# A change to a kernel

A Trainium2 kernel in Tile. Each change is traced through the code before it is run; then its result is given, and at the end why.

## The inputs

From the reference program:

~~~python
D_MODEL = 2048
BATCH = 1
SEQ = 256
DEPTH = 2
HEAD_DIM = 128
N_HEADS_A = 8
N_HEADS_B = 8
Q_BLOCK = 128
MOBA_BLOCK = 256
MOBA_TOPK = 3
MOBA_Q_CHUNK = 64
N_BUCKETS = 32
MAX_DISTANCE = 128
MLA_HEADS = 16
MLA_Q_RANK = 512
MLA_KV_RANK = 512
MLA_NOPE = 128
MLA_ROPE = 64
MLA_V = 128
ROPE_THETA = 10000.0
D_FF = -(-8 * D_MODEL // (3 * 256)) * 256
DEEPNORM_ALPHA = (2 * DEPTH) ** 0.25
DEEPNORM_BETA = (8 * DEPTH) ** -0.25
N_EVEN = (DEPTH + 1) // 2
N_ODD = DEPTH // 2
DA = N_HEADS_A * HEAD_DIM
DB = N_HEADS_B * HEAD_DIM
AB_SPLITS = (DA, 2 * DA, 3 * DA, 3 * DA + N_HEADS_A,
             3 * DA + N_HEADS_A + DB, 3 * DA + N_HEADS_A + 2 * DB)
AB_IN = 3 * DA + N_HEADS_A + 3 * DB
AB_OUT = DA + DB
MLA_IN = MLA_Q_RANK + MLA_KV_RANK + MLA_ROPE
kernel_name = "fox_moba_mla_deepnorm_hybrid"
_drawn_inputs = setup_inputs
def setup_inputs(seed: int = 0) -> dict:
    key = jax.random.key(seed)
    ks = jax.random.split(key, 16)
    f32 = jnp.float32
    def w(k, shape, fan_in, gain=1.0):
        return jax.random.normal(k, shape, f32) * (gain * fan_in ** -0.5)
    x = jax.random.normal(ks[0], (BATCH, SEQ, D_MODEL), f32)
    ab_w_in = w(ks[1], (N_EVEN, D_MODEL, AB_IN), D_MODEL)
    ab_forget_bias = 3.0 + 0.1 * jax.random.normal(ks[2], (N_EVEN, N_HEADS_A), f32)
    ab_w_out = w(ks[3], (N_EVEN, AB_OUT, D_MODEL), AB_OUT, DEEPNORM_BETA)
    rel_bias = 0.2 * jax.random.normal(ks[4], (N_BUCKETS, N_HEADS_B), f32)
    mla_w_in = w(ks[5], (N_ODD, D_MODEL, MLA_IN), D_MODEL)
    mla_q_norm = 1.0 + 0.02 * jax.random.normal(ks[6], (N_ODD, MLA_Q_RANK), f32)
    mla_kv_norm = 1.0 + 0.02 * jax.random.normal(ks[7], (N_ODD, MLA_KV_RANK), f32)
    mla_w_uq = w(ks[8], (N_ODD, MLA_Q_RANK, MLA_HEADS * (MLA_NOPE + MLA_ROPE)), MLA_Q_RANK)
    mla_w_ukv = w(ks[9], (N_ODD, MLA_KV_RANK, MLA_HEADS * (MLA_NOPE + MLA_V)), MLA_KV_RANK)
    mla_w_out = w(ks[10], (N_ODD, MLA_HEADS * MLA_V, D_MODEL), MLA_HEADS * MLA_V, DEEPNORM_BETA)
    ffn_w_gate = w(ks[11], (DEPTH, D_MODEL, D_FF), D_MODEL)
    ffn_w_up = w(ks[12], (DEPTH, D_MODEL, D_FF), D_MODEL)
    ffn_w_down = w(ks[13], (DEPTH, D_FF, D_MODEL), D_FF, DEEPNORM_BETA)
    ln_g = 1.0 + 0.02 * jax.random.normal(ks[14], (DEPTH, 2, D_MODEL), f32)
    ln_b = 0.02 * jax.random.normal(ks[15], (DEPTH, 2, D_MODEL), f32)
    return {"x": x, "ab_w_in": ab_w_in, "ab_forget_bias": ab_forget_bias,
            "ab_w_out": ab_w_out, "rel_bias": rel_bias, "mla_w_in": mla_w_in,
            "mla_q_norm": mla_q_norm, "mla_kv_norm": mla_kv_norm, "mla_w_uq": mla_w_uq,
            "mla_w_ukv": mla_w_ukv, "mla_w_out": mla_w_out, "ffn_w_gate": ffn_w_gate,
            "ffn_w_up": ffn_w_up, "ffn_w_down": ffn_w_down, "ln_g": ln_g, "ln_b": ln_b}
def setup_inputs(seed=0):
    import zlib
    import numpy as np
    out = dict(_drawn_inputs(seed))
    spreads = {}
    factors = {'ab_forget_bias': 64.0, 'rel_bias': 6.364, 'mla_q_norm': 8.0, 'mla_kv_norm': 8.0}
    for name, (base, spread) in spreads.items():
        noise = np.random.default_rng([zlib.crc32(name.encode()), seed]).standard_normal(out[name].shape)
        drawn = base * np.exp(spread * noise) if base else spread * noise
        out[name] = __import__('jax').numpy.asarray(drawn.astype(out[name].dtype))
    for name, factor in factors.items():
        out[name] = (out[name] * factor).astype(out[name].dtype)
    return out
~~~

## The kernel

This version passes the check below. Parts that the changes do not touch are left out, as marked.

~~~python
import math
from contextlib import ExitStack
import concourse.bass as bass
import concourse.tile as tile
from concourse import mybir
from concourse.masks import make_identity
from concourse._compat import with_exitstack
F32 = mybir.dt.float32
F32R = mybir.dt.float32r
AF = mybir.ActivationFunctionType
ALU = mybir.AluOpType
P = 128
S = 256
D = 2048
DFF = 5632
ALPHA = 4 ** 0.25
BIG = 1.0e30
HPMAX = 1040
NRAW = 5
NW = 9
LEAD = 5
GAPS = (2, 2, 2)
QA, KA, VA, FA, QB, KB, VB = 0, 1024, 2048, 3072, 3080, 4104, 5128
C_R1, C_UU, C_MA, C_COS, C_SIN, C_OH, C_N = 0, 256, 512, 768, 896, 1024, 1280
class Chunk:
    def __init__(self, name, xs, kslots, subs, src, tags=("mm",)):
        self.name = name
        self.xs = xs
        self.kslots = kslots
        self.subs = subs
        self.src = src
        self.tags = tags
        self.nh = len(kslots) // 2
        self.n = sum(n for n, _ in subs) if subs else 0
        self.ps = {}
        self.done = None
@with_exitstack
def trunk_kernel(ctx: ExitStack, tc: tile.TileContext, x, ab_w_in, b_f, ab_w_out,
# ... lines 39 to 41 left out
    PSUM = bass.MemoryType.PSUM
    const = ctx.enter_context(tc.tile_pool(name="const", bufs=1))
    feed = ctx.enter_context(tc.tile_pool(name="feed", bufs=1))
    psum = ctx.enter_context(tc.tile_pool(name="psum", bufs=1, space=PSUM))
    dram = ctx.enter_context(tc.tile_pool(name="dram", bufs=1, space=bass.MemoryType.DRAM))
    ctx.enter_context(tc.manual_schedule())
    XH = const.tile([P, 16, S], F32R, name="XH")
    XL = const.tile([P, 16, S], F32R, name="XL")
    YH = const.tile([P, 16, S], F32R, name="YH")
    YL = const.tile([P, 16, S], F32R, name="YL")
    ident = const.tile([P, P], F32, name="ident")
    R1 = const.tile([P, 256], F32R, name="R1")
    UU = const.tile([P, 256], F32, name="UU")
    MA = const.tile([P, 256], F32, name="MA")
    COS = const.tile([P, 2, 64], F32, name="COS")
    SIN = const.tile([P, 2, 64], F32, name="SIN")
    LFH = const.tile([P, 2, 8], F32R, name="LFH")
    LFL = const.tile([P, 2, 8], F32, name="LFL")
    neghalf = const.tile([P, 1], F32, name="neghalf")
    xs_d = dram.tile([S, D], F32, name="xs_d")
    t_d = dram.tile([8, P, 384], F32, name="t_d")
    make_identity(nc, ident)
    nc.gpsimd.memset(neghalf, -0.5)
    cnt = [0]
    def uid(s):
        cnt[0] += 1
        return f"{s}{cnt[0]}"
    def ptile(tag):
        return psum.tile([P, 512], F32, name=uid(tag), tag=tag,
                         bufs={"mm": 4, "att": 2, "tp": 2}[tag])
    def hilo(hi, lo, src):
        nc.scalar.activation(hi, src, AF.Copy)
        nc.vector.tensor_tensor(lo, src, hi.bitcast(F32), op=ALU.subtract)
    def mm3(o, lh, ll, rh, rl, start, stop):
        nc.tensor.matmul(o, lh, rh, start=start, stop=False)
        nc.tensor.matmul(o, lh, rl, start=False, stop=False)
        nc.tensor.matmul(o, ll, rh, start=False, stop=stop)
    visits = []
    chunks = {}
    def add_chunk(name, xs, kslots, srcs, tags=None):
        subs = []
        o = 0
        for n in srcs[0]:
            subs.append((n, o))
            o += n
        c = Chunk(name, xs, kslots, subs, srcs[1], tags or ("mm",) * len(subs))
        c.n = o
        chunks[name] = c
        return c
    def kmajor(c, hs=None):
        for h in (range(c.nh) if hs is None else hs):
            visits.append((c, h, (0, 1)))
    def lead_end(c):
        kmajor(c, range(c.nh - LEAD))
        for t in (0, 1):
            for h in range(c.nh - LEAD, c.nh):
                visits.append((c, h, (t,)))
    def lead_begin(c):
        for t in (0, 1):
            for h in range(LEAD):
                visits.append((c, h, (t,)))
        kmajor(c, range(LEAD, c.nh))
    def rows(w, k0, cols):
        return [(o, n, w[k0:k0 + 256, c0:c0 + n].rearrange("(k p) c -> p k c", p=P))
                for o, n, c0 in cols]
    K16 = list(range(16))
    w0 = ab_w_in[0]
    for g in range(4):
        q0, k0, v0 = ((QA, KA, VA) if g < 2 else (QB, KB, VB))
        h4 = (g % 2) * 4
        if g == 0:
            c = add_chunk("v0", "X", K16, ([260, 260], lambda h: rows(
                w0, h * 256, [(0, 512, VA), (512, 8, FA)])), ("mm", "att"))
        else:
            c = add_chunk(f"v{g}", "X", K16, ([512], lambda h, a=v0 + h4 * P: rows(
                w0, h * 256, [(0, 512, a)])))
        kmajor(c)
        for u in range(2):
# ... lines 120 to 122 left out
            kmajor(c)
    def w_out_part(pre, w):
        cs = [add_chunk(f"{pre}{c}", "Y", K16, ([512], lambda h, c=c: rows(
            w, h * 256, [(0, 512, c * 512)]))) for c in range(4)]
# ... lines 127 to 132 left out
    GROUPS = ((0, 1, 2), (3, 4, 5, 6), (7, 8, 9, 10))
# ... lines 134 to 177 left out
    for i, (c, h, toks) in enumerate(visits):
        if (c.name, h) not in pid:
            pid[c.name, h] = len(pieces)
            pieces.append((c, h))
        last_use[c.name, h] = i
    raws, wts = {}, {}
    def feed_dma(j):
        if j >= len(pieces):
            return
        c, h = pieces[j]
        r = feed.tile([P, HPMAX], F32, name=uid("raw"), tag="raw", bufs=NRAW)
        v = r[:, :2 * c.n].rearrange("p (k c) -> p k c", k=2)
        for o, n, src in c.src(h):
            nc.sync.dma_start(v[:, :, o:o + n], src)
        raws[j] = r
    use_pool = set()
    def feed_split(j):
        if j >= len(pieces):
            return
        c, h = pieces[j]
        r = raws.pop(j)
        wh = feed.tile([P, HPMAX], F32R, name=uid("wh"), tag="wh", bufs=NW)
        wl = feed.tile([P, HPMAX], F32R, name=uid("wl"), tag="wl", bufs=NW)
        n = 2 * c.n
        nc.scalar.activation(wh[:, :n], r[:, :n], AF.Copy)
        eng = nc.gpsimd if j in use_pool else nc.vector
        eng.tensor_tensor(wl[:, :n], r[:, :n], wh[:, :n].bitcast(F32), op=ALU.subtract)
        wts[j] = (wh[:, :n].rearrange("p (k c) -> p k c", k=2),
                  wl[:, :n].rearrange("p (k c) -> p k c", k=2))
    fs = {}
    def feed_more(lim):
        while fs["nsp"] < min(lim, len(pieces)):
            feed_split(fs["nsp"])
            fs["nsp"] += 1
            while fs["nd"] < len(pieces) and fs["nd"] - fs["nsp"] < NRAW:
                feed_dma(fs["nd"])
                fs["nd"] += 1
    def emit_visit(i):
        c, h, toks = visits[i]
        j = pid[c.name, h]
        wh, wl = wts[j]
        ah, al = (XH, XL) if c.xs == "X" else (YH, YL)
        for t in toks:
            if t not in c.ps:
                c.ps[t] = [ptile(tag) for tag in c.tags]
        for kk in range(2):
            slot = c.kslots[2 * h + kk]
            for t in toks:
                ts_ = slice(t * P, (t + 1) * P)
                for si, (n, o) in enumerate(c.subs):
                    mm3(c.ps[t][si][:, :n], ah[:, slot, ts_], al[:, slot, ts_],
                        wh[:, kk, o:o + n], wl[:, kk, o:o + n],
                        start=(h == 0 and kk == 0), stop=(h == c.nh - 1 and kk == 1))
    chains = []
    early, late = [], []
    def flush(fns):
        todo, fns[:] = list(fns), []
        for fn in todo:
            fn()
    head_state = {}
    def run_chains(i, cap, depth):
        left = dict(cap)
        for ch in list(chains):
            if i < ch["ready"]:
                continue
            prev = head_state.get(ch["head"] - depth, 99)
            if prev < ch["stage"] + 2:
                continue
            fn, res, gap = ch["fns"][ch["stage"]]
            if left[res] == 0:
                continue
            left[res] -= 1
            fn()
            ch["stage"] += 1
            ch["ready"] = i + gap
            last = ch["stage"] == len(ch["fns"])
            head_state[ch["head"]] = 99 if last else ch["stage"]
            if last:
                chains.remove(ch)
    def add_chain(head, fns, ready):
        chains.append({"head": head, "fns": fns, "stage": 0, "ready": ready})
        head_state[head] = 0
    after = {}
    def at(key, fn):
        after.setdefault(key, []).append(fn)
    hold = {}
    pools = {}
    def open_pool(nm):
        es = ExitStack()
        pools[nm] = (es, es.enter_context(tc.tile_pool(name=uid(nm), bufs=1)))
        return pools[nm][1]
    def close_pool(nm):
        pools.pop(nm)[0].close()
    def transposes(srcs):
        tp = ptile("tp")
        for i, s_ in enumerate(srcs):
            nc.tensor.transpose(tp[:, i * P:(i + 1) * P], s_, ident)
        return tp
    def softmax_stage(pool, bufs, head, sp, mask_t, st):
        pt = pool.tile([P, 384], F32, name=uid("P"), tag="P", bufs=bufs)
        sm = pool.tile([P, 8], F32, name=uid("sm"), tag="sm", bufs=bufs)
        for q, (a, b) in enumerate(((0, 128), (128, 384))):
            m = mask_t[:, 128:256] if q == 0 else mask_t
            nc.vector.tensor_tensor_reduce(
                out=pt[:, a:b], in0=sp[:, a:b], in1=m, scale=1.0, scalar=-3.0e38,
                op0=ALU.add, op1=ALU.max, accum_out=sm[:, q:q + 1])
        nc.vector.tensor_scalar(sm[:, 2:4], sm[:, 0:2], -1.0, None, op0=ALU.mult)
        def norm():
            nc.vector.reciprocal(sm[:, 6:8], sm[:, 4:6])
            for q, (a, b) in enumerate(((0, 128), (128, 384))):
                nc.vector.tensor_scalar(pt[:, a:b], pt[:, a:b], sm[:, 6 + q:7 + q], None,
                                        op0=ALU.mult)
        def exps():
            for q, (a, b) in enumerate(((0, 128), (128, 384))):
                nc.scalar.activation(pt[:, a:b], pt[:, a:b], AF.Exp, bias=sm[:, 2 + q:3 + q],
                                     accum_out=sm[:, 4 + q:5 + q])
            early.append(norm)
        late.append(exps)
        st["P"] = pt
    def make_head(pool, bufs, slot, srcs, mask_fn, vget, extra=None, pre=None):
        st = {}
        def s0():
            tp = transposes(srcs())
            qh = pool.tile([P, 512], F32R, name=uid("qkh"), tag="qkh", bufs=bufs)
            ql = pool.tile([P, 512], F32R, name=uid("qkl"), tag="qkl", bufs=bufs)
            hilo(qh, ql, tp)
            st["qk"] = (qh, ql)
            if pre is not None:
                pre(st)
        def s1():
            qh, ql = st["qk"]
            sp = ptile("att")
            for q, (a, b) in enumerate(((0, 128), (128, 384))):
                n = b - a
                qs = slice(q * P, (q + 1) * P)
                mm3(sp[:, a:b], qh[:, qs], ql[:, qs], qh[:, 256:256 + n], ql[:, 256:256 + n],
                    True, extra is None)
                if extra is not None:
                    extra(st, sp, q, a, b)
            softmax_stage(pool, bufs, slot, sp, mask_fn(), st)
        def s2():
            pt = st["P"]
            tp = transposes([pt[:, i * P:(i + 1) * P] for i in range(3)])
            ph = pool.tile([P, 384], F32R, name=uid("ph"), tag="ph", bufs=bufs)
            pl = pool.tile([P, 384], F32R, name=uid("pl"), tag="pl", bufs=bufs)
            hilo(ph, pl, tp[:, :384])
            st["PT"] = (ph, pl)
        def s3():
            ph, pl = st["PT"]
            yp = ptile("att")
            v0h, v0l = vget(0)
            v1h, v1l = vget(1)
            mm3(yp[:, 0:256], v0h, v0l, ph[:, 0:256], pl[:, 0:256], True, False)
            mm3(yp[:, 128:256], v1h, v1l, ph[:, 256:384], pl[:, 256:384], False, True)
            hilo(YH[:, slot, :], YL[:, slot, :], yp[:, :256])
        return [(s0, "tp", GAPS[0]), (s1, "att", GAPS[1]), (s2, "tp", GAPS[2]),
                (s3, "att", 1)]
    apool = open_pool("ab")
    T = {}
    vt = {}
    ZL = apool.tile([P, 2, 8], F32, name="ZL")
    BF = apool.tile([P, 8], F32, name="BF")
    def load_consts():
        ctile = feed.tile([P, HPMAX], F32, name="ctile", tag="raw", bufs=NRAW)
        oh = apool.tile([P, 256], F32, name="oh", tag="T", bufs=2)[:32, :]
        rb = apool.tile([32, 8], F32, name="rb")
        nc.sync.dma_start(ctile[:, :256], cst[:, C_R1:C_R1 + 256])
        nc.sync.dma_start(UU, cst[:, C_UU:C_UU + 256])
        nc.sync.dma_start(MA, cst[:, C_MA:C_MA + 256])
        nc.sync.dma_start(COS, cst[:, C_COS:C_COS + 128].rearrange("p (t c) -> p t c", t=2))
        nc.sync.dma_start(SIN, cst[:, C_SIN:C_SIN + 128].rearrange("p (t c) -> p t c", t=2))
        nc.sync.dma_start(oh, cst[:32, C_OH:C_OH + 256])
        nc.sync.dma_start(rb, rel_bias)
        nc.gpsimd.tensor_copy(R1, ctile[:, :256])
        return oh, rb
    def toeplitz_prep(oh, rb):
        fp = ptile("tp")
        nc.tensor.matmul(fp[:8, :256], rb, oh, start=True, stop=True)
        fr = apool.tile([P, 384], F32, name="fr", tag="P", bufs=2)[:8, :]
        nc.gpsimd.memset(fr[:, 256:384], -BIG)
        nc.scalar.activation(fr[:, :256], fp[:8, :256], AF.Copy)
        nc.sync.dma_start(t_d, fr.unsqueeze(1).broadcast_to([8, P, 384]))
    def load_T(hb):
        tt = apool.tile([P, 256], F32, name=uid("T"), tag="T", bufs=2)
        nc.sync.dma_start(tt, bass.AP(tensor=t_d.tensor, offset=t_d.offset + hb * P * 384 + 127,
                                      ap=[[383, P], [1, 256]]))
        T[hb] = tt
    def log_forget(ps):
        w = apool.tile([P, 6, 16], F32, name="lfw")
        z, e, s_, s2, pp, az = (w[:, i, :] for i in range(6))
# ... lines 368 to 372 left out
        nc.vector.tensor_scalar(s_, e, 2.0, None, op0=ALU.add)
        nc.vector.reciprocal(s_, s_)
        nc.vector.tensor_tensor(s_, e, s_, op=ALU.mult)
        nc.vector.tensor_tensor(s2, s_, s_, op=ALU.mult)
        nc.vector.tensor_scalar(pp, s2, 1.0 / 17.0, None, op0=ALU.mult)
        for k in (15, 13, 11, 9, 7, 5, 3):
            nc.vector.scalar_tensor_tensor(pp, pp, 1.0 / k, s2, op0=ALU.add, op1=ALU.mult)
        nc.vector.scalar_tensor_tensor(pp, pp, 1.0, s_, op0=ALU.add, op1=ALU.mult)
        nc.vector.tensor_scalar(pp, pp, 2.0, None, op0=ALU.mult)
        lf = ZL.rearrange("p t h -> p (t h)")
        nc.vector.scalar_tensor_tensor(lf, z, 0.0, pp, op0=ALU.min, op1=ALU.subtract)
        hilo(LFH, LFL, ZL)
    def v_evac(g, c):
        def done(t):
            if t == 0:
                vt[g] = (apool.tile([P, 2, 512], F32R, name=uid("vh"), tag="vh", bufs=2),
                         apool.tile([P, 2, 512], F32R, name=uid("vl"), tag="vl", bufs=2))
            vh, vl = vt[g]
            if g == 0:
                if t == 1:
                    for tt in range(2):
                        hilo(vh[:, tt, :260], vl[:, tt, :260], c.ps[tt][0][:, :260])
                        hilo(vh[:, tt, 260:512], vl[:, tt, 260:512], c.ps[tt][1][:, :252])
                    log_forget(c.ps)
            else:
                hilo(vh[:, t, :], vl[:, t, :], c.ps[t][0])
        return done
    SC0 = 128 ** -0.5
    def head_ab(hd, qk, u):
        isA = hd < 8
        g = hd // 4
        vcol = slice((hd % 4) * P, (hd % 4 + 1) * P)
        hb = hd - 8
        def srcs():
            return [qk[:, 0, u * P:(u + 1) * P], qk[:, 1, u * P:(u + 1) * P],
                    qk[:, 0, 256 + u * P:256 + (u + 1) * P],
                    qk[:, 1, 256 + u * P:256 + (u + 1) * P]]
        def vget(t):
            return vt[g][0][:, t, vcol], vt[g][1][:, t, vcol]
        def pre(st):
            lh = apool.tile([P, 384], F32R, name=uid("Lh"), tag="Lh", bufs=2)
            ll = apool.tile([P, 384], F32R, name=uid("Ll"), tag="Ll", bufs=2)
            for o, lf in ((lh, LFH.bitcast(F32)), (ll, LFL)):
                nc.gpsimd.tensor_scalar(o[:, 0:256], UU, lf[:, 0, hd:hd + 1], None, op0=ALU.mult)
                nc.gpsimd.tensor_scalar(o[:, 256:384], UU[:, 0:128], lf[:, 1, hd:hd + 1], None,
                                        op0=ALU.mult)
            st["L"] = (lh, ll)
        def extra(st, sp, q, a, b):
            lh, ll = st["L"]
            G = R1[:, 128:256]
            if q == 0:
                nc.tensor.matmul(sp[:, 0:128], lh[:, 0:128], G, start=False, stop=False)
                nc.tensor.matmul(sp[:, 0:128], ll[:, 0:128], G, start=False, stop=True)
            else:
                nc.tensor.matmul(sp[:, 128:256], lh[:, 128:256], G, start=False, stop=False)
                nc.tensor.matmul(sp[:, 128:256], ll[:, 128:256], G, start=False, stop=False)
                nc.tensor.matmul(sp[:, 128:384], lh[:, 256:384], R1, start=False, stop=False)
                nc.tensor.matmul(sp[:, 128:384], ll[:, 256:384], R1, start=False, stop=True)
        return make_head(apool, 2, hd, srcs, (lambda: MA) if isA else (lambda: T[hb]), vget,
                         extra if isA else None, pre if isA else None)
    def qk_evac(g, u, c):
        def done(t):
            if t == 0:
                c.tok = apool.tile([P, 2, 512], F32, name=uid("qk"), tag="qk", bufs=1)
            nc.scalar.activation(c.tok[:, t, 0:256], c.ps[t][0][:, 0:256], AF.Copy, scale=SC0)
            nc.scalar.activation(c.tok[:, t, 256:512], c.ps[t][0][:, 256:512], AF.Copy)
            if t == 1:
                for v in range(2):
                    hd = g * 4 + u * 2 + v
                    add_chain(hd, head_ab(hd, c.tok, v), cur[0] + 1)
                    if hd >= 8:
                        load_T(hd - 8)
        return done
    cur = [0]
    for g in range(4):
        chunks[f"v{g}"].done = v_evac(g, chunks[f"v{g}"])
# ... lines 449 to 451 left out
    def open_ffn(layer, src):
        fp = open_pool("ffn")
        ff["pool"] = fp
        ff["X"] = fp.tile([P, 2, D], F32, name=uid("X"), tag="X")
        ff["G"] = fp.tile([P, D], F32, name=uid("G"), tag="G")
        ff["B"] = fp.tile([P, D], F32, name=uid("B"), tag="B")
        ff["st"] = fp.tile([P, 2, 4, 6], F32, name=uid("st"), tag="st")
        ff["mv"] = fp.tile([P, 2, 8], F32, name=uid("mv"), tag="mv")
# ... lines 460 to 463 left out
    def load_gb(layer, i):
        nc.sync.dma_start(ff["G"], ln_g[layer, i:i + 1, :].broadcast_to([P, D]))
        nc.sync.dma_start(ff["B"], ln_b[layer, i:i + 1, :].broadcast_to([P, D]))
    def residual(ps, t, n, first, stats):
        xb = ff["X"][:, t, n * 512:(n + 1) * 512]
# ... lines 469 to 474 left out
    def ln_norm(t, final, mid=None):
        X, G, B = ff["X"], ff["G"], ff["B"]
# ... lines 477 to 499 left out
    def ln_T(t, n):
        X = ff["X"]
        tp = transposes([X[:, t, n * 512 + k * P:n * 512 + (k + 1) * P] for k in range(4)])
        sl = (slice(None), slice(4 * n, 4 * n + 4), slice(t * P, (t + 1) * P))
        hilo(XH[sl], XL[sl], tp.rearrange("p (k c) -> p k c", k=4))
    def setup_ln(c3, nxt, final=False, post=None):
        b0 = c3.nh - LEAD
        def mid():
            if fs["nsp"] < len(pieces):
                use_pool.add(fs["nsp"])
                feed_more(fs["nsp"] + 1)
# ... lines 511 to 530 left out
        at((nxt.name, LEAD - 1, (1,)), lambda: ln_T(1, 3))
    def w_out_done(pre):
        for n in range(4):
            c = chunks[f"{pre}{n}"]
            c.done = lambda t, c=c, n=n: residual(c.ps[t][0], t, n, True, True)
    def ffn_done(layer):
        for gi, grp in enumerate(GROUPS):
            for li, f in enumerate(grp):
                cg, cu = chunks[f"g{layer}_{f}"], chunks[f"u{layer}_{f}"]
                hs = {}
                def g_done(t, cg=cg, hs=hs):
                    hs[t] = ff["pool"].tile([P, 512], F32, name=uid("s"), tag="s", bufs=4)
                    nc.scalar.activation(hs[t], cg.ps[t][0], AF.Silu)
                def u_done(t, cu=cu, hs=hs):
                    nc.vector.tensor_tensor(hs[t], hs[t], cu.ps[t][0], op=ALU.mult)
                def h_T(t, hs=hs, li=li):
                    tp = transposes([hs[t][:, k * P:(k + 1) * P] for k in range(4)])
                    sl = (slice(None), slice(4 * li, 4 * li + 4), slice(t * P, (t + 1) * P))
                    hilo(YH[sl], YL[sl], tp.rearrange("p (k c) -> p k c", k=4))
# ... lines 550 to 562 left out
    def spill(t):
        nc.sync.dma_start(xs_d[t * P:(t + 1) * P, :], ff["X"][:, t, :])
# ... lines 565 to 570 left out
    ml = {}
    def open_mla():
        ml["a"] = open_pool("mla")
        pre = ml["p"] = open_pool("mpre")
        ml["gq"] = pre.tile([P, 512], F32, name="gq")
        ml["gk"] = pre.tile([P, 512], F32, name="gk")
        nc.sync.dma_start(ml["gq"], q_g[0:1, :].broadcast_to([P, 512]))
        nc.sync.dma_start(ml["gk"], kv_g[0:1, :].broadcast_to([P, 512]))
        ml["ss"] = pre.tile([P, 2, 8], F32, name="ss")
        ml["lat"] = [pre.tile([P, 512], F32, name=f"lat{i}") for i in range(4)]
        ml["kr"] = pre.tile([P, 2, 2, P], F32, name="krt")
        ml["k0"] = pre.tile([P, 2, 64], F32, name="kr0")
        ml["k1"] = pre.tile([P, 2, 64], F32, name="kr1")
        nc.gpsimd.memset(ml["kr"], 0.0)
    def rms_scale(t, i):
        ss = ml["ss"]
        nc.vector.tensor_scalar(ss[:, t, 4 + i:5 + i], ss[:, t, i:i + 1], 1.0 / 512, 1e-6,
                                op0=ALU.mult, op1=ALU.add)
        nc.gpsimd.tensor_tensor(ss[:, t, 6 + i:7 + i], ss[:, t, 4 + i:5 + i], neghalf, op=ALU.pow)
        return ss[:, t, 6 + i:7 + i]
    def m0_done(t):
# ... lines 592 to 596 left out
    def m1_done(t):
        nc.scalar.activation(ml["lat"][2 + t][:, :288], chunks["m1"].ps[t][0][:, :288], AF.Square,
                             accum_out=ml["ss"][:, t, 1:2])
    def m2_done(t):
# ... lines 601 to 612 left out
        if t == 1:
            k0, k1, kr = ml["k0"], ml["k1"], ml["kr"]
            nc.gpsimd.tensor_tensor(k1[:, :, 0:32], k0[:, :, 32:64], SIN[:, :, 0:32], op=ALU.mult)
            nc.gpsimd.tensor_tensor(k1[:, :, 32:64], k0[:, :, 0:32], SIN[:, :, 32:64], op=ALU.mult)
            nc.gpsimd.tensor_tensor(k0, k0, COS, op=ALU.mult)
            nc.gpsimd.tensor_tensor(kr[:, 0, :, 0:64], k0, k1, op=ALU.add)
            nc.gpsimd.tensor_tensor(kr[:, 1, :, 64:128], k0, k1, op=ALU.add)
    def lat_T(i, t):
        la = ml["lat"][2 * i + t]
        tp = transposes([la[:, k * P:(k + 1) * P] for k in range(4)])
        sl = (slice(None), slice(4 * i, 4 * i + 4), slice(t * P, (t + 1) * P))
        hilo(XH[sl], XL[sl], tp.rearrange("p (k c) -> p k c", k=4))
    def kr_T():
        kr = ml["kr"]
        tp = transposes([kr[:, e, t, :] for e in range(2) for t in range(2)])
        hilo(XH[:, 14:16, :], XL[:, 14:16, :], tp.rearrange("p (k c) -> p k c", k=2))
        close_pool("mpre")
        ml["h"] = open_pool("mhd")
    chunks["m0"].done = m0_done
# ... lines 632 to 638 left out
    qtok, ktok = {}, {}
    def uq_done(p, c):
        def done(t):
            if t == 0:
                qtok[p] = (ml["a"].tile([P, 2, 2, 192], F32, name=uid("qt"), tag="qt", bufs=2),
                           ml["a"].tile([P, 2, 2, 64], F32, name=uid("qr"), tag="qr", bufs=2))
            q = qtok[p][0]
            nc.scalar.activation(q[:, t].rearrange("p h c -> p (h c)"), c.ps[t][0][:, :384],
                                 AF.Copy, scale=SC1)
            if t == 1:
                qr = qtok[p][1]
                tmp = ml["a"].tile([P, 2, 2, 64], F32, name=uid("qm"), tag="qm", bufs=1)
                for tt in range(2):
                    qx = q[:, tt, :, 128:192]
                    sa = SIN[:, tt, 0:32].unsqueeze(1).broadcast_to([P, 2, 32])
                    sb = SIN[:, tt, 32:64].unsqueeze(1).broadcast_to([P, 2, 32])
                    ca = COS[:, tt, :].unsqueeze(1).broadcast_to([P, 2, 64])
                    nc.gpsimd.tensor_tensor(tmp[:, tt, :, 0:32], qx[:, :, 32:64], sa, op=ALU.mult)
                    nc.gpsimd.tensor_tensor(tmp[:, tt, :, 32:64], qx[:, :, 0:32], sb, op=ALU.mult)
                    nc.gpsimd.tensor_tensor(qx, qx, ca, op=ALU.mult)
                    nc.gpsimd.tensor_tensor(qr[:, tt], qx, tmp[:, tt], op=ALU.add)
                add_chain(200 + 4 * p, [(lambda: rope_T(p), "tp", 1)], cur[0] + (2 if p else 4))
        return done
    qrope = {}
    def rope_T(p):
        qr = qtok[p][1]
        tp = transposes([qr[:, t].rearrange("p h c -> p (h c)") for t in range(2)])
        rh = ml["h"].tile([P, 256], F32R, name=uid("rh"), tag="rh", bufs=2)
        rl = ml["h"].tile([P, 256], F32R, name=uid("rl"), tag="rl", bufs=2)
        hilo(rh, rl, tp[:, :256])
        qrope[p] = (rh, rl)
    def head_mla(hd):
        p, u = hd // 2, hd % 2
        q, qr = qtok[p]
        k = ktok[p]
        def srcs():
            return [q[:, 0, u, 0:128], q[:, 1, u, 0:128], k[:, 0, u, :], k[:, 1, u, :]]
        def extra(st, sp, qi, a, b):
            rh, rl = qrope[p]
            qs = slice(qi * P, (qi + 1) * P)
            mm3(sp[:, a:b], rh[:, qs], rl[:, qs], XH[:, 14 + u, 0:b - a], XL[:, 14 + u, 0:b - a],
                False, True)
        def vget(t):
            s_ = 8 + 2 * (p % 3) + t
            return XH[:, s_, u * P:(u + 1) * P], XL[:, s_, u * P:(u + 1) * P]
        return make_head(ml["h"], 3, hd, srcs, lambda: MA, vget, extra)
    def kv_done(p, c):
        def done(t):
            if t == 0:
                ktok[p] = ml["a"].tile([P, 2, 2, P], F32, name=uid("kt"), tag="kt", bufs=2)
            kv = c.ps[t][0].rearrange("p (h c) -> p h c", h=2)
            nc.scalar.activation(ktok[p][:, t], kv[:, :, 0:128], AF.Copy)
            s_ = 8 + 2 * (p % 3) + t
            hilo(XH[:, s_, :].rearrange("p (h c) -> p h c", h=2),
                 XL[:, s_, :].rearrange("p (h c) -> p h c", h=2), kv[:, :, 128:256])
            if t == 1:
                for u in range(2):
                    hd = 2 * p + u
                    add_chain(100 + hd, head_mla(hd), cur[0] + 1)
        return done
    for p in range(8):
        chunks[f"uq{p}"].done = uq_done(p, chunks[f"uq{p}"])
        chunks[f"kv{p}"].done = kv_done(p, chunks[f"kv{p}"])
    xview = x[0].rearrange("(t p) c -> p t c", p=P)
    xb = {}
    def load_x(b):
        v = apool.tile([P, 2, 512], F32, name=uid("xb"), tag=("vh", "vl")[b % 2], bufs=2)
        nc.sync.dma_start(v, xview[:, :, b * 512:(b + 1) * 512])
        xb[b] = v
    def x_T(b):
        for t in range(2):
            tp = transposes([xb[b][:, t, k * P:(k + 1) * P] for k in range(4)])
            sl = (slice(None), slice(4 * b, 4 * b + 4), slice(t * P, (t + 1) * P))
            hilo(XH[sl], XL[sl], tp.rearrange("p (k c) -> p k c", k=4))
    load_x(0)
    feed_dma(0)
    feed_dma(1)
    load_x(1)
    feed_dma(2)
    x_T(0)
    feed_split(0)
    feed_dma(3)
    feed_split(1)
    load_x(2)
    x_T(1)
    feed_split(2)
    feed_dma(4)
    load_x(3)
    feed_split(3)
    feed_dma(5)
    nc.sync.dma_start(BF, b_f[0:1, :].broadcast_to([P, 8]))
    fs.update(nsp=4, nd=6)
    for i, (c, h, toks) in enumerate(visits):
        cur[0] = i
        emit_visit(i)
        flush(early)
        if h == c.nh - 1 and c.done is not None:
            for t in toks:
                c.done(t)
        if c.name == "v0" and h in (1, 3):
            x_T(2 if h == 1 else 3)
        for fn in after.get((c.name, h, toks), ()):
            fn()
        if c.name == "qk00" and h == 1:
            cc = load_consts()
        if c.name == "qk01" and h == 6:
            toeplitz_prep(*cc)
        if chains:
            if "ab" in pools:
                run_chains(i, {"tp": 1, "att": 1}, 2)
            else:
                run_chains(i, {"tp": 2, "att": 1}, 3)
        if last_use[c.name, h] == i:
            j = pid[c.name, h]
            feed_more(min(j + NW + 1, 5 + (3 * i) // 2, hold.get((c.name, h, toks), 10 ** 6)))
        flush(late)
        if c.name in ("oa0", "oa1", "om0", "om1") and not chains and not ff.get(c.name[:2]):
            pre = c.name[:2]
            ff[pre] = True
            if pre == "oa":
                close_pool("ab")
                open_ffn(0, x[0])
# ... lines 761 to 769 left out
_INS = ["x", "ab_w_in", "ab_forget_bias", "ab_w_out", "rel_bias", "mla_w_in", "mla_q_norm",
        "mla_kv_norm", "mla_w_uq", "mla_w_ukv", "mla_w_out", "ffn_w_gate", "ffn_w_up",
        "ffn_w_down", "ln_g", "ln_b"]
def _constants():
    import numpy as np
    c = np.zeros((P, C_N), np.float32)
    j = np.arange(P)[:, None]
    s = np.arange(P)[None, :]
    c[:, C_R1:C_R1 + 128] = 1.0
    c[:, C_R1 + 128:C_R1 + 256] = (j > s)
    c[:, C_UU:C_UU + 128] = (j <= s)
    c[:, C_UU + 128:C_UU + 256] = 1.0
    c[:, C_MA + 128:C_MA + 256] = np.where(s > j, np.float32(-BIG), np.float32(0.0))
    inv = np.float32(10000.0) ** (-np.arange(0, 64, 2, dtype=np.float32) / np.float32(64))
    ang = np.arange(S, dtype=np.float32)[:, None] * inv[None, :].astype(np.float32)
    cos, sin = np.cos(ang), np.sin(ang)
    for t in range(2):
        r = slice(t * P, (t + 1) * P)
        c[:, C_COS + t * 64:C_COS + t * 64 + 64] = np.concatenate([cos[r], cos[r]], 1)
        c[:, C_SIN + t * 64:C_SIN + t * 64 + 64] = np.concatenate([-sin[r], sin[r]], 1)
# ... lines 790 to 797 left out
def kernel(**inputs):
# ... lines 799 to 805 left out
    for name, a in [(n, _np.ascontiguousarray(inputs[n])) for n in _INS] + [("cst", _constants())]:
        arrays[f"in_{name}_dram"] = a
        args.append(nc.dram_tensor(f"in_{name}_dram", a.shape, _mybir.dt.from_np(a.dtype),
                                   kind="ExternalInput").ap())
    args.append(nc.dram_tensor("out_0_dram", (1, S, D), F32, kind="ExternalOutput").ap())
# ... lines 811 to 815 left out
~~~

## The check

Each version is built for the chip and then run in the instruction-level simulator with its race detector on. The run must end, and the outputs must be finite and agree with the reference within bounds. A version can fail by a data race, a semaphore race, a deadlock, NaN or inf, wrong values, a read of memory that it has not written, or a refusal by the build. The simulator fills memory that was never written with NaN and refuses most reads of bytes that still belong to an earlier tile. Tile gives a tile its slot at its first write; tiles of one tag take their slots in the order in which the code first writes them, while other ready work may be reordered; a deadlock over slots is found when the kernel is built.

## Change 1, to the kernel above

~~~diff
--- before.py
+++ after.py
@@ -19,9 +19,11 @@
 NRAW = 5
 NW = 9
 LEAD = 5
+NWARM = 13
 GAPS = (2, 2, 2)
 QA, KA, VA, FA, QB, KB, VB = 0, 1024, 2048, 3072, 3080, 4104, 5128
-C_R1, C_UU, C_MA, C_COS, C_SIN, C_OH, C_N = 0, 256, 512, 768, 896, 1024, 1280
+C_UU, C_MA, C_COS, C_SIN, C_OH, C_FX, C_N = 0, 256, 512, 640, 768, 1024, 1040
+HB4 = (4, 0, 8, 12)
 class Chunk:
     def __init__(self, name, xs, kslots, subs, src, tags=("mm",)):
         self.name = name
@@ -50,18 +52,17 @@
     YH = const.tile([P, 16, S], F32R, name="YH")
     YL = const.tile([P, 16, S], F32R, name="YL")
     ident = const.tile([P, P], F32, name="ident")
-    R1 = const.tile([P, 256], F32R, name="R1")
+    identr = const.tile([P, P], F32R, name="identr")
     UU = const.tile([P, 256], F32, name="UU")
     MA = const.tile([P, 256], F32, name="MA")
     COS = const.tile([P, 2, 64], F32, name="COS")
     SIN = const.tile([P, 2, 64], F32, name="SIN")
-    LFH = const.tile([P, 2, 8], F32R, name="LFH")
-    LFL = const.tile([P, 2, 8], F32, name="LFL")
     neghalf = const.tile([P, 1], F32, name="neghalf")
     xs_d = dram.tile([S, D], F32, name="xs_d")
     t_d = dram.tile([8, P, 384], F32, name="t_d")
     make_identity(nc, ident)
     nc.gpsimd.memset(neghalf, -0.5)
+    nc.gpsimd.tensor_copy(identr, ident)
     cnt = [0]
     def uid(s):
         cnt[0] += 1
@@ -108,10 +109,10 @@
     w0 = ab_w_in[0]
     for g in range(4):
         q0, k0, v0 = ((QA, KA, VA) if g < 2 else (QB, KB, VB))
-        h4 = (g % 2) * 4
+        h4 = HB4[g] % 8
         if g == 0:
             c = add_chunk("v0", "X", K16, ([260, 260], lambda h: rows(
-                w0, h * 256, [(0, 512, VA), (512, 8, FA)])), ("mm", "att"))
+                w0, h * 256, [(0, 520, VA + 512)])), ("mm", "att"))
         else:
             c = add_chunk(f"v{g}", "X", K16, ([512], lambda h, a=v0 + h4 * P: rows(
                 w0, h * 256, [(0, 512, a)])))
@@ -181,17 +182,18 @@
             pieces.append((c, h))
         last_use[c.name, h] = i
     raws, wts = {}, {}
-    def feed_dma(j):
+    def feed_dma(j, halves=False):
         if j >= len(pieces):
             return
         c, h = pieces[j]
         r = feed.tile([P, HPMAX], F32, name=uid("raw"), tag="raw", bufs=NRAW)
         v = r[:, :2 * c.n].rearrange("p (k c) -> p k c", k=2)
         for o, n, src in c.src(h):
-            nc.sync.dma_start(v[:, :, o:o + n], src)
+            for k in ((slice(0, 1), slice(1, 2)) if halves else (slice(0, 2),)):
+                nc.sync.dma_start(v[:, k, o:o + n], src[:, k, :])
         raws[j] = r
     use_pool = set()
-    def feed_split(j):
+    def feed_split(j, halves=False):
         if j >= len(pieces):
             return
         c, h = pieces[j]
@@ -199,9 +201,10 @@
         wh = feed.tile([P, HPMAX], F32R, name=uid("wh"), tag="wh", bufs=NW)
         wl = feed.tile([P, HPMAX], F32R, name=uid("wl"), tag="wl", bufs=NW)
         n = 2 * c.n
-        nc.scalar.activation(wh[:, :n], r[:, :n], AF.Copy)
         eng = nc.gpsimd if j in use_pool else nc.vector
-        eng.tensor_tensor(wl[:, :n], r[:, :n], wh[:, :n].bitcast(F32), op=ALU.subtract)
+        for a, b in (((0, c.n), (c.n, n)) if halves else ((0, n),)):
+            nc.scalar.activation(wh[:, a:b], r[:, a:b], AF.Copy)
+            eng.tensor_tensor(wl[:, a:b], r[:, a:b], wh[:, a:b].bitcast(F32), op=ALU.subtract)
         wts[j] = (wh[:, :n].rearrange("p (k c) -> p k c", k=2),
                   wl[:, :n].rearrange("p (k c) -> p k c", k=2))
     fs = {}
@@ -221,6 +224,8 @@
             if t not in c.ps:
                 c.ps[t] = [ptile(tag) for tag in c.tags]
         for kk in range(2):
+            if kk == 1 and i in mids:
+                mids[i]()
             slot = c.kslots[2 * h + kk]
             for t in toks:
                 ts_ = slice(t * P, (t + 1) * P)
@@ -244,9 +249,10 @@
             if prev < ch["stage"] + 2:
                 continue
             fn, res, gap = ch["fns"][ch["stage"]]
-            if left[res] == 0:
-                continue
-            left[res] -= 1
+            if res is not None:
+                if left[res] == 0:
+                    continue
+                left[res] -= 1
             fn()
             ch["stage"] += 1
             ch["ready"] = i + gap
@@ -272,6 +278,11 @@
         tp = ptile("tp")
         for i, s_ in enumerate(srcs):
             nc.tensor.transpose(tp[:, i * P:(i + 1) * P], s_, ident)
+        return tp
+    def transposes_r(srcs):
+        tp = psum.tile([P, 512], F32R, name=uid("tpr"), tag="tp", bufs=2)
+        for i, s_ in enumerate(srcs):
+            nc.tensor.transpose(tp[:, i * P:(i + 1) * P], s_, identr)
         return tp
     def softmax_stage(pool, bufs, head, sp, mask_t, st):
         pt = pool.tile([P, 384], F32, name=uid("P"), tag="P", bufs=bufs)
@@ -336,19 +347,37 @@
     T = {}
     vt = {}
     ZL = apool.tile([P, 2, 8], F32, name="ZL")
+    LF4 = apool.tile([P, 2, 32], F32, name="LF4")
     BF = apool.tile([P, 8], F32, name="BF")
+    FX = {}
+    def fox_prep():
+        cp = ptile("tp")
+        nc.tensor.matmul(cp[:32, 0:256], LF4[:, 0, :], UU, start=True, stop=False)
+        nc.tensor.matmul(cp[:32, 128:256], LF4[:, 1, :], UU[:, 0:128], start=False, stop=True)
+        ch = apool.tile([32, 256], F32R, name="ch", tag="R", bufs=2)
+        cl = apool.tile([P, 256], F32, name="cl", tag="T", bufs=2)[:32, :]
+        t1 = apool.tile([P, 256], F32, name="t1", tag="T", bufs=2)[:32, :]
+        C = FX["C"] = apool.tile([32, 256], F32R, name="foxC")
+        B = FX["B"] = apool.tile([32, 256], F32, name="foxB")
+        m = FX["m"]
+        hilo(ch, cl, cp[:32, :256])
+        for o, i in ((C, 0), (B, 3)):
+            nc.vector.tensor_scalar(t1, cl, m[:, i + 1:i + 2], m[:, i + 2:i + 3], op0=ALU.mult,
+                                    op1=ALU.add)
+            nc.vector.scalar_tensor_tensor(o, ch.bitcast(F32), m[:, i:i + 1], t1, op0=ALU.mult,
+                                           op1=ALU.add)
     def load_consts():
-        ctile = feed.tile([P, HPMAX], F32, name="ctile", tag="raw", bufs=NRAW)
         oh = apool.tile([P, 256], F32, name="oh", tag="T", bufs=2)[:32, :]
         rb = apool.tile([32, 8], F32, name="rb")
-        nc.sync.dma_start(ctile[:, :256], cst[:, C_R1:C_R1 + 256])
+        FX["m"] = apool.tile([32, 16], F32, name="foxm")
+        nc.sync.dma_start(FX["m"], cst[:32, C_FX:C_FX + 16])
         nc.sync.dma_start(UU, cst[:, C_UU:C_UU + 256])
-        nc.sync.dma_start(MA, cst[:, C_MA:C_MA + 256])
+        nc.gpsimd.memset(MA[:, 0:128], 0.0)
+        nc.sync.dma_start(MA[:, 128:256], cst[:, C_MA:C_MA + 128])
         nc.sync.dma_start(COS, cst[:, C_COS:C_COS + 128].rearrange("p (t c) -> p t c", t=2))
         nc.sync.dma_start(SIN, cst[:, C_SIN:C_SIN + 128].rearrange("p (t c) -> p t c", t=2))
         nc.sync.dma_start(oh, cst[:32, C_OH:C_OH + 256])
         nc.sync.dma_start(rb, rel_bias)
-        nc.gpsimd.tensor_copy(R1, ctile[:, :256])
         return oh, rb
     def toeplitz_prep(oh, rb):
         fp = ptile("tp")
@@ -381,7 +410,8 @@
         nc.vector.tensor_scalar(pp, pp, 2.0, None, op0=ALU.mult)
         lf = ZL.rearrange("p t h -> p (t h)")
         nc.vector.scalar_tensor_tensor(lf, z, 0.0, pp, op0=ALU.min, op1=ALU.subtract)
-        hilo(LFH, LFL, ZL)
+        nc.gpsimd.tensor_copy(LF4.rearrange("p t (r h) -> p t r h", r=4),
+                              ZL.unsqueeze(2).broadcast_to([P, 2, 4, 8]))
     def v_evac(g, c):
         def done(t):
             if t == 0:
@@ -398,9 +428,8 @@
                 hilo(vh[:, t, :], vl[:, t, :], c.ps[t][0])
         return done
     SC0 = 128 ** -0.5
-    def head_ab(hd, qk, u):
+    def head_ab(hd, g, qk, u):
         isA = hd < 8
-        g = hd // 4
         vcol = slice((hd % 4) * P, (hd % 4 + 1) * P)
         hb = hd - 8
         def srcs():
@@ -410,24 +439,12 @@
         def vget(t):
             return vt[g][0][:, t, vcol], vt[g][1][:, t, vcol]
         def pre(st):
-            lh = apool.tile([P, 384], F32R, name=uid("Lh"), tag="Lh", bufs=2)
-            ll = apool.tile([P, 384], F32R, name=uid("Ll"), tag="Ll", bufs=2)
-            for o, lf in ((lh, LFH.bitcast(F32)), (ll, LFL)):
-                nc.gpsimd.tensor_scalar(o[:, 0:256], UU, lf[:, 0, hd:hd + 1], None, op0=ALU.mult)
-                nc.gpsimd.tensor_scalar(o[:, 256:384], UU[:, 0:128], lf[:, 1, hd:hd + 1], None,
-                                        op0=ALU.mult)
-            st["L"] = (lh, ll)
+            r = apool.tile([32, 256], F32R, name=uid("R"), tag="R", bufs=2)
+            nc.gpsimd.tensor_scalar(r, FX["B"], FX["m"][:, 6 + hd:7 + hd], None, op0=ALU.mult)
+            st["R"] = r
         def extra(st, sp, q, a, b):
-            lh, ll = st["L"]
-            G = R1[:, 128:256]
-            if q == 0:
-                nc.tensor.matmul(sp[:, 0:128], lh[:, 0:128], G, start=False, stop=False)
-                nc.tensor.matmul(sp[:, 0:128], ll[:, 0:128], G, start=False, stop=True)
-            else:
-                nc.tensor.matmul(sp[:, 128:256], lh[:, 128:256], G, start=False, stop=False)
-                nc.tensor.matmul(sp[:, 128:256], ll[:, 128:256], G, start=False, stop=False)
-                nc.tensor.matmul(sp[:, 128:384], lh[:, 256:384], R1, start=False, stop=False)
-                nc.tensor.matmul(sp[:, 128:384], ll[:, 256:384], R1, start=False, stop=True)
+            nc.tensor.matmul(sp[:, a:b], FX["C"][:, q * P:(q + 1) * P], st["R"][:, :b - a],
+                             start=False, stop=True)
         return make_head(apool, 2, hd, srcs, (lambda: MA) if isA else (lambda: T[hb]), vget,
                          extra if isA else None, pre if isA else None)
     def qk_evac(g, u, c):
@@ -438,8 +455,8 @@
             nc.scalar.activation(c.tok[:, t, 256:512], c.ps[t][0][:, 256:512], AF.Copy)
             if t == 1:
                 for v in range(2):
-                    hd = g * 4 + u * 2 + v
-                    add_chain(hd, head_ab(hd, c.tok, v), cur[0] + 1)
+                    hd = HB4[g] + u * 2 + v
+                    add_chain(g * 4 + u * 2 + v, head_ab(hd, g, c.tok, v), cur[0] + 1)
                     if hd >= 8:
                         load_T(hd - 8)
         return done
@@ -578,10 +595,9 @@
         nc.sync.dma_start(ml["gk"], kv_g[0:1, :].broadcast_to([P, 512]))
         ml["ss"] = pre.tile([P, 2, 8], F32, name="ss")
         ml["lat"] = [pre.tile([P, 512], F32, name=f"lat{i}") for i in range(4)]
-        ml["kr"] = pre.tile([P, 2, 2, P], F32, name="krt")
+        ml["kr"] = pre.tile([P, 2, 2, P], F32R, name="krt")
         ml["k0"] = pre.tile([P, 2, 64], F32, name="kr0")
         ml["k1"] = pre.tile([P, 2, 64], F32, name="kr1")
-        nc.gpsimd.memset(ml["kr"], 0.0)
     def rms_scale(t, i):
         ss = ml["ss"]
         nc.vector.tensor_scalar(ss[:, t, 4 + i:5 + i], ss[:, t, i:i + 1], 1.0 / 512, 1e-6,
@@ -615,8 +631,12 @@
             nc.gpsimd.tensor_tensor(k1[:, :, 0:32], k0[:, :, 32:64], SIN[:, :, 0:32], op=ALU.mult)
             nc.gpsimd.tensor_tensor(k1[:, :, 32:64], k0[:, :, 0:32], SIN[:, :, 32:64], op=ALU.mult)
             nc.gpsimd.tensor_tensor(k0, k0, COS, op=ALU.mult)
-            nc.gpsimd.tensor_tensor(kr[:, 0, :, 0:64], k0, k1, op=ALU.add)
-            nc.gpsimd.tensor_tensor(kr[:, 1, :, 64:128], k0, k1, op=ALU.add)
+            nc.gpsimd.tensor_tensor(k0, k0, k1, op=ALU.add)
+            for u in range(2):
+                nc.scalar.activation(kr[:, 0, :, u * 64:u * 64 + 64], k0, AF.Copy)
+                nc.gpsimd.tensor_tensor(kr[:, 1, :, u * 64:u * 64 + 64], k0,
+                                        kr[:, 0, :, u * 64:u * 64 + 64].bitcast(F32),
+                                        op=ALU.subtract)
     def lat_T(i, t):
         la = ml["lat"][2 * i + t]
         tp = transposes([la[:, k * P:(k + 1) * P] for k in range(4)])
@@ -624,8 +644,9 @@
         hilo(XH[sl], XL[sl], tp.rearrange("p (k c) -> p k c", k=4))
     def kr_T():
         kr = ml["kr"]
-        tp = transposes([kr[:, e, t, :] for e in range(2) for t in range(2)])
-        hilo(XH[:, 14:16, :], XL[:, 14:16, :], tp.rearrange("p (k c) -> p k c", k=2))
+        tp = transposes_r([kr[:, e, t, :] for e in range(2) for t in range(2)])
+        nc.scalar.activation(XH[:, 14:16, :], tp.rearrange("p (k c) -> p k c", k=2).bitcast(F32),
+                             AF.Copy)
         close_pool("mpre")
         ml["h"] = open_pool("mhd")
     chunks["m0"].done = m0_done
@@ -657,16 +678,24 @@
                     nc.gpsimd.tensor_tensor(tmp[:, tt, :, 32:64], qx[:, :, 0:32], sb, op=ALU.mult)
                     nc.gpsimd.tensor_tensor(qx, qx, ca, op=ALU.mult)
                     nc.gpsimd.tensor_tensor(qr[:, tt], qx, tmp[:, tt], op=ALU.add)
-                add_chain(200 + 4 * p, [(lambda: rope_T(p), "tp", 1)], cur[0] + (2 if p else 4))
+                add_chain(200 + 4 * p, [(lambda: rope_split(p), None, 1),
+                                        (lambda: rope_T(p), "tp", 1)], cur[0] + (1 if p else 3))
         return done
     qrope = {}
+    def rope_split(p):
+        qr = qtok[p][1]
+        qs = ml["a"].tile([P, 2, 2, 2, 64], F32R, name=uid("qs"), tag="qs", bufs=1)
+        nc.scalar.activation(qs[:, :, :, 0, :], qr, AF.Copy)
+        nc.gpsimd.tensor_tensor(qs[:, :, :, 1, :], qr, qs[:, :, :, 0, :].bitcast(F32),
+                                op=ALU.subtract)
+        qrope[p] = qs
     def rope_T(p):
-        qr = qtok[p][1]
-        tp = transposes([qr[:, t].rearrange("p h c -> p (h c)") for t in range(2)])
-        rh = ml["h"].tile([P, 256], F32R, name=uid("rh"), tag="rh", bufs=2)
-        rl = ml["h"].tile([P, 256], F32R, name=uid("rl"), tag="rl", bufs=2)
-        hilo(rh, rl, tp[:, :256])
-        qrope[p] = (rh, rl)
+        qs = qrope[p]
+        tp = transposes_r([qs[:, t, u].rearrange("p a c -> p (a c)") for u in range(2)
+                           for t in range(2)])
+        rh = ml["h"].tile([P, 2, 256], F32R, name=uid("rh"), tag="rh", bufs=2)
+        nc.scalar.activation(rh, tp.rearrange("p (u c) -> p u c", u=2).bitcast(F32), AF.Copy)
+        qrope[p] = rh
     def head_mla(hd):
         p, u = hd // 2, hd % 2
         q, qr = qtok[p]
@@ -674,10 +703,9 @@
         def srcs():
             return [q[:, 0, u, 0:128], q[:, 1, u, 0:128], k[:, 0, u, :], k[:, 1, u, :]]
         def extra(st, sp, qi, a, b):
-            rh, rl = qrope[p]
-            qs = slice(qi * P, (qi + 1) * P)
-            mm3(sp[:, a:b], rh[:, qs], rl[:, qs], XH[:, 14 + u, 0:b - a], XL[:, 14 + u, 0:b - a],
-                False, True)
+            rh = qrope[p][:, u, qi * P:(qi + 1) * P]
+            nc.tensor.matmul(sp[:, a:b], rh, XH[:, 14, 0:b - a], start=False, stop=False)
+            nc.tensor.matmul(sp[:, a:b], rh, XH[:, 15, 0:b - a], start=False, stop=True)
         def vget(t):
             s_ = 8 + 2 * (p % 3) + t
             return XH[:, s_, u * P:(u + 1) * P], XL[:, s_, u * P:(u + 1) * P]
@@ -701,33 +729,35 @@
         chunks[f"kv{p}"].done = kv_done(p, chunks[f"kv{p}"])
     xview = x[0].rearrange("(t p) c -> p t c", p=P)
     xb = {}
-    def load_x(b):
-        v = apool.tile([P, 2, 512], F32, name=uid("xb"), tag=("vh", "vl")[b % 2], bufs=2)
-        nc.sync.dma_start(v, xview[:, :, b * 512:(b + 1) * 512])
-        xb[b] = v
-    def x_T(b):
-        for t in range(2):
-            tp = transposes([xb[b][:, t, k * P:(k + 1) * P] for k in range(4)])
-            sl = (slice(None), slice(4 * b, 4 * b + 4), slice(t * P, (t + 1) * P))
-            hilo(XH[sl], XL[sl], tp.rearrange("p (k c) -> p k c", k=4))
-    load_x(0)
-    feed_dma(0)
+    def load_x(b, half=None):
+        if b not in xb:
+            xb[b] = apool.tile([P, 2, 512], F32, name=uid("xb"), tag=("vh", "vl")[b % 2], bufs=2)
+        lo, hi = {None: (0, 512), 0: (0, 256), 1: (256, 512)}[half]
+        nc.sync.dma_start(xb[b][:, :, lo:hi], xview[:, :, b * 512 + lo:b * 512 + hi])
+    def x_T(h):
+        v = xb[h // 2]
+        o = (h % 2) * 256
+        tp = transposes([v[:, t, o + k * P:o + (k + 1) * P] for k in range(2) for t in range(2)])
+        sl = (slice(None), slice(2 * h, 2 * h + 2), slice(None))
+        hilo(XH[sl], XL[sl], tp.rearrange("p (k c) -> p k c", k=2))
+    mids = {i: (lambda i=i: x_T(i + 1)) for i in range(7)}
+    warm = psum.tile([P, 512], F32, name="warm", tag="tp", bufs=2)
+    load_x(0, 0)
+    feed_dma(0, True)
+    load_x(0, 1)
     feed_dma(1)
     load_x(1)
     feed_dma(2)
+    feed_dma(3)
+    load_x(2)
+    feed_dma(4)
+    for _ in range(NWARM):
+        nc.tensor.transpose(warm[:, 0:P], ident, ident)
     x_T(0)
-    feed_split(0)
-    feed_dma(3)
-    feed_split(1)
-    load_x(2)
-    x_T(1)
-    feed_split(2)
-    feed_dma(4)
+    feed_split(0, True)
     load_x(3)
-    feed_split(3)
-    feed_dma(5)
     nc.sync.dma_start(BF, b_f[0:1, :].broadcast_to([P, 8]))
-    fs.update(nsp=4, nd=6)
+    fs.update(nsp=1, nd=5)
     for i, (c, h, toks) in enumerate(visits):
         cur[0] = i
         emit_visit(i)
@@ -735,12 +765,12 @@
         if h == c.nh - 1 and c.done is not None:
             for t in toks:
                 c.done(t)
-        if c.name == "v0" and h in (1, 3):
-            x_T(2 if h == 1 else 3)
         for fn in after.get((c.name, h, toks), ()):
             fn()
         if c.name == "qk00" and h == 1:
             cc = load_consts()
+        if c.name == "qk00" and h == 6:
+            fox_prep()
         if c.name == "qk01" and h == 6:
             toeplitz_prep(*cc)
         if chains:
@@ -750,7 +780,7 @@
                 run_chains(i, {"tp": 2, "att": 1}, 3)
         if last_use[c.name, h] == i:
             j = pid[c.name, h]
-            feed_more(min(j + NW + 1, 5 + (3 * i) // 2, hold.get((c.name, h, toks), 10 ** 6)))
+            feed_more(min(j + NW + 1, 2 + (3 * i) // 2, hold.get((c.name, h, toks), 10 ** 6)))
         flush(late)
         if c.name in ("oa0", "oa1", "om0", "om1") and not chains and not ff.get(c.name[:2]):
             pre = c.name[:2]
@@ -775,11 +805,15 @@
     c = np.zeros((P, C_N), np.float32)
     j = np.arange(P)[:, None]
     s = np.arange(P)[None, :]
-    c[:, C_R1:C_R1 + 128] = 1.0
-    c[:, C_R1 + 128:C_R1 + 256] = (j > s)
+    r = np.arange(32)
+    for i, v in enumerate((r < 8, (r >= 8) & (r < 16), r >= 16,
+                           -1.0 * ((r >= 16) & (r < 24)), -1.0 * (r >= 24), r < 16)):
+        c[:32, C_FX + i] = v
+    for h in range(8):
+        c[:32, C_FX + 6 + h] = (r % 8 == h)
     c[:, C_UU:C_UU + 128] = (j <= s)
     c[:, C_UU + 128:C_UU + 256] = 1.0
-    c[:, C_MA + 128:C_MA + 256] = np.where(s > j, np.float32(-BIG), np.float32(0.0))
+    c[:, C_MA:C_MA + 128] = np.where(s > j, np.float32(-BIG), np.float32(0.0))
     inv = np.float32(10000.0) ** (-np.arange(0, 64, 2, dtype=np.float32) / np.float32(64))
     ang = np.arange(S, dtype=np.float32)[:, None] * inv[None, :].astype(np.float32)
     cos, sin = np.cos(ang), np.sin(ang)
~~~

### Trace

1. The diff, hunk by hunk.
 - Constants: `NWARM`, `HB4`, and a new `cst` column map ending at `C_FX = 1024`, `C_N = 1040`.
 - Const pool: `R1`, `LFH`, `LFL` go; `identr` F32R [128,128] comes.
 - Group order: `h4 = HB4[g] % 8`; chunk `v0` becomes one 520-column source.
 - `feed_dma`/`feed_split`: optional halves.
 - `emit_visit`: `mids[i]()` before `kk == 1`.
 - `run_chains`: a `None` resource.
 - `transposes_r`: an F32R PSUM tile of tag `tp`.
 - `fox_prep`: one `tp` bank; tiles `ch` (tag `R`), `cl` and `t1` (tag `T`), `foxC`, `foxB`.
 - `load_consts`: `ctile` goes, `foxm` comes, `MA` is half memset. `oh` keeps tag `T`.
 - `log_forget`: fills `LF4`.
 - `head_ab`: `R` tiles replace `Lh`/`Ll`; one matmul in `extra`.
 - MLA: `kr`, `qs`, `rh` hold hi/lo parts side by side.
 - Start-up: half x loads, warm transposes, `fs.update(nsp=1, nd=5)`.
 - Main loop: `fox_prep()` at `qk00` h 6, feed limit `2 + (3*i)//2`.
 - `_constants`: new masks.

2. Column map. UU is 0..255, UU's second half starting at 128; MA 256..383 (one half only); hence `C_MA, C_COS, C_SIN, C_OH, C_FX` = 256, 512, 640, 768, 1024 by the tuple `C_UU, C_MA, C_COS, C_SIN, C_OH, C_FX, C_N = 0, 256, 512, 640, 768, 1024, 1040`. COS takes 128 columns to 639, SIN to 767, OH 256 to 1023, FX 16. `m[:, 6 + hd:7 + hd]` reaches column 13 at most. No overlap.

3. Does `v0` still deliver the forget columns? The source starts at `VA + 512` = 2560 and runs 520 columns to 3080: 512 V columns of heads 4 to 7, then 3072..3079, which is `FA`. `HB4[0] = 4` gives heads 4..7, and `vcol` uses `hd % 4`. Group 1 has heads 0..3 from `VA`. The lines that add the `qk` chunks are left out; their use of `h4` is not guessed at.

4. Start-up. `x_T(h)` writes slots 2h and 2h+1 of `XH`/`XL`. Visit 0 uses slots 0, 1, filled by `x_T(0)`; `mids[0]` fills 2, 3 before visit 1; `mids[6]` fills 14, 15 before visit 7. The x tiles: b = 0, 2 in the two `vh` slots, 1, 3 in the two `vl` slots, read by h up to 7 before `v_evac` makes the next tiles.
 Feed: `nsp` = 1; after visit 0 the limit is 2, after visit 1 it is 3, after visit 2 it is 5. Visit 1 needs piece 1, visit 2 piece 2, visit 3 piece 3: each is split. Raw tiles 0..4 fill the five slots; after split 1, `nd - nsp` = 3 allows pieces 5 and 6, whose slots 0 and 1 have had their readers written. The count closes.

5. Warm transposes write `warm` thirteen times in one tile from `ident`, written by `make_identity`. Nothing reads `warm`, and its slot can be released after the last transpose. `x_T(0)` takes the other `tp` slot. No hold-up here.

6. Tag `T` during group 0. Question: how many tiles of tag `T` are live at once, against `bufs=2`?
 - `load_consts`, called at `qk00` h 1: `oh = apool.tile([P, 256], F32, name="oh", tag="T", bufs=2)[:32, :]`, first written by `nc.sync.dma_start(oh, ...)`. Its only reader is `nc.tensor.matmul(fp[:8, :256], rb, oh, ...)` in `toeplitz_prep`, called at `qk01` h 6.
 - `fox_prep`, called at `qk00` h 6, before that: `cl` with tag `T`, first written by the vector subtract of `hilo(ch, cl, cp[:32, :256])`. It takes the second slot.
 - `t1` with tag `T`, first written by `nc.vector.tensor_scalar(t1, cl, ...)`. That instruction reads `cl`, so `cl` cannot have been released; `cl` is also read on the second trip of the loop.
 So `t1` is the third live tile over two slots, and must take `oh`'s slot.

7. When is `oh` released? A release depends on all accessors, and the matmul in `toeplitz_prep` is one. In the code's order it stands at `qk01` h 6, eight visits after `fox_prep`. On VectorE, the `t1` write comes first, and behind it stand the `wl` subtracts of the next `feed_split` calls. The Trainium skill (page "TensorE: Matmul & The Clock Gate") states that VectorE is strict FIFO, and that TensorE keeps matmuls in program order and only pulls weight loads ahead. With nine `wl` slots the feed runs ahead a limited number of pieces, but this need not decide the matter, as the next step shows.

8. Could the `toeplitz_prep` matmul be moved ahead of the `t1` write? Its output is `fp = ptile("tp")`, so `fp` takes its `tp` slot in the code's order among `tp` tiles. The chain of the first head is added at `qk00` h 7 with `ready = cur[0] + 1`, that is `qk01` h 0. There s0 runs; with `GAPS = (2, 2, 2)`, s1 runs at h 2 and s2 at h 4. s2 writes a `tp` tile by `transposes([pt[...]])`, before `fp` at h 6.
 That `tp` tile needs `pt`, which needs the scores of s1, whose `extra` multiplies `FX["C"]` by `st["R"]`. `FX["C"]` is written from `t1`, and `R` from `FX["B"]`, also from `t1`.
 So: `t1` waits for `oh`'s slot; `oh` waits for the matmul into `fp`; `fp` comes after s2's `tp` tile; that tile waits for `t1`. The cycle closes even if other ready work moves.

9. Was the sharing sound before? In the earlier code only `oh` used `T` before `load_T`, and `load_T` first runs when a head has `hd >= 8`, in group 2, after `toeplitz_prep`. Two slots sufficed there; `cl` and `t1` are the added claimants.

10. Tag `R`: `ch`, then head 4's `R`, then head 5's `R` over two slots. `ch` is last read in `fox_prep`, so the third takes its slot. This tag alone causes no cycle.

11. Fox values. `LF4` repeats the eight heads four times, so `cp` is the running sum on 32 rows. Rows 0..7 of `C` are hi, 8..15 lo, 16..31 ones; `B` has ones for r < 16 and −hi, −lo below. The masked contraction gives c_q − c_k. `q == 1` takes columns 128..255 for C and 0..255 for R. Values agree with the forget bias.

12. MLA. `kr[:, 0]` holds hi twice, `kr[:, 1]` lo twice; the transposes go [e, t] into slots 14 and 15. `rh` stacks q hi and lo over 128 rows. Two matmuls give all four products. `kr` is fully written for both u before `kr_T`, so the removed memset leaves no unwritten bytes. `transposes_r` writes F32R from F32R, the input dtype, as the PSUM page of the Trainium skill asks of transposes.

13. Weighing. Values, coverage and indices hold in the printed lines. The one fault is certain on every schedule: three live tiles of tag `T` on two slots, the third waiting on a reader that itself waits on it. Since slot waits are resolved at build time, the forecast is that the build finds a deadlock at the first write of `t1`.

Verdict before the run: it deadlocks (chance of passing: 4 in 100).

### Result

The version deadlocked.

~~~text
DeadlockException: Deadlock detected!
Tile t1_658 (needed by I-663, InstTensorScalarPtr from kernel.py::365) is waiting for a slot of tag 'T' of pool 'ab1' (bufs=2); all of that tag's slots are held by cl_657, oh_535.
Tile raw93_671 (needed by I-672, InstDMACopy from kernel.py::193) is waiting for a slot of tag 'raw' of pool 'feed' (bufs=5); all of that tag's slots are held by raw77_576, raw80_595, raw83_614, raw86_621, raw89_639.
If the tiles on a line above must be live at the same time, raise bufs= for their tag or give some of them another tag.
  line 845, in kernel: with _tile.TileContext(nc) as tc:
~~~

## Trying a fix

Step 6 of the trace already counted this fault, and steps 7 and 8 closed its cycle: `t1_658`, needed by I-663, finds both slots of tag `T` held by `cl_657` and `oh_535`. The line for `raw93_671` is likely a consequence, since feed subtracts stand behind `t1` on VectorE. Moving `t1` to tag `P`, unused until the first scores, suffices.

~~~diff
--- before.py
+++ after.py
@@ -357,5 +357,5 @@
         ch = apool.tile([32, 256], F32R, name="ch", tag="R", bufs=2)
         cl = apool.tile([P, 256], F32, name="cl", tag="T", bufs=2)[:32, :]
-        t1 = apool.tile([P, 256], F32, name="t1", tag="T", bufs=2)[:32, :]
+        t1 = apool.tile([P, 384], F32, name="t1", tag="P", bufs=2)[:32, :256]
         C = FX["C"] = apool.tile([32, 256], F32R, name="foxC")
         B = FX["B"] = apool.tile([32, 256], F32, name="foxB")
~~~

Tag `T` now carries only `oh` and `cl` until `load_T`. `t1` is the first claimant of tag `P`, and its readers all stand in `fox_prep`, so the first heads' `P` tiles and `fr` find it released. The `P` slots already hold 384 columns, so the pool does not grow. What remains is a fault the deadlock hid, in values or in a left-out line; passing is more likely. Chance of passing: 79 in 100.

The patched version passed the check.

The pass confirms that tag `T` holds `oh` and `cl` without a cycle once `t1` leaves it; the patched version was not run on a chip. The patch cures the fault and gives up no part of the change. `t1` now shares two slots with the `P` tiles, but the first head's scores need `FX["C"]` and `st["R"]`, made from `t1`, anyway. The link from `t1` to `raw93_671` was not tested on its own.

## Why change 1 failed

The deciding rule is the one stated under "The check": a tile takes its slot at its first write, in the order of the code for its tag, and a wait for a slot that nothing can end is found when the kernel is built. Before the change, `oh` had no rival in `T` until the first `load_T`, at `hd >= 8`, so two slots were enough.

The trace in hindsight. Steps 6 and 8 decided it, and they hold: the first counted the claimants, the second closed the escape through reordering. The visit order in step 8, and the eight visits of step 7, rest partly on left-out lines, since the creation of the `qk` chunks and the assignment of their `done` are not printed.

The first run built no program, so it settled nothing about the values. The patched version ran with the fox and MLA code of steps 11 and 12 in place, and its outputs agreed with the reference within the bounds.

To carry over. When new temporaries are given an existing tag, count every tile of that tag whose last use still lies ahead in code order, and check whether the use that would free a slot itself waits for the new tile, through its data, through the order of its engine's queue or through the slots of another tag, as here through `tp`.
